# A change to a kernel

A Trainium2 kernel in raw Bass. Each change is traced through the code before it is run; then its result is given, and at the end why.

## The inputs

From the reference program:

~~~python
D_MODEL = 1024
BATCH = 1
SEQ = 256
DEPTH = 2
GRID_W = 64
CTX_LEN = 256
N_MIXERS = 4
Q_BLOCK = 128
ROPE_BASE = 10000.0
EPS = 1e-6
NEG_INF = -1e30
GQA_HEADS = 16
GQA_KV_HEADS = 4
GQA_HEAD_DIM = 64
MLA_HEADS = 16
MLA_NOPE_DIM = 64
MLA_ROPE_DIM = 32
MLA_V_DIM = 64
MLA_Q_LORA = 384
MLA_KV_LORA = 256
DIFF_HEADS = 8
DIFF_HEAD_DIM = 64
NA_HEADS = 16
NA_HEAD_DIM = 64
NA_ROWS = 8
NA_COLS = 16
NA_QROWS = Q_BLOCK // GRID_W
FFN_DIM = 2816
N_EVEN = (DEPTH + 1) // 2
N_ODD = DEPTH // 2
MIX_WIDTH = 1024
A_GROUPS = 4
A_GROUP_DIM = 128
A_WIDTH = A_GROUPS * A_GROUP_DIM
CHUNK = 128
SGU_LN_EPS = 1e-5
B_HEADS = 8
B_HEAD_DIM = 64
B_WIDTH = B_HEADS * B_HEAD_DIM
DECAY_LORA = 64
ICLR_LORA = 64
GATE_LORA = 128
B_IN = 3 * B_WIDTH + DECAY_LORA + ICLR_LORA + GATE_LORA
RWKV_GN_EPS = 64e-5
IN0 = 2 * A_WIDTH + B_IN
C_HEADS = 8
C_KV_HEADS = 2
C_GROUP = C_HEADS // C_KV_HEADS
C_HEAD_DIM = 64
C_WIDTH = C_HEADS * C_HEAD_DIM
KV_WIDTH = C_KV_HEADS * C_HEAD_DIM
N_BRANCH = 3
def setup_inputs(seed=0):
    out = dict(first_inputs(seed))
    for name, value in second_inputs(seed + 1).items():
        if name != "x":
            out[name + "_2"] = value
    return out
def setup_inputs(seed=0):
    import zlib
    import numpy as np
    out = dict(_drawn_inputs(seed))
    spreads = {}
    factors = {'norm1_g': 5.851,
     'gqa_q_norm_g': 8.0,
     'gqa_k_norm_g': 8.0,
     'mla_q_norm_g': 8.0,
     'mla_kv_norm_g': 8.0,
     'rwkv_w2_2': 4.327,
     'nsa_cmp_pos_k_2': 19.951,
     'moe_router_b_2': 3.997,
     'sgu_ln_b_2': 7.167,
     'rwkv_gn_b_2': 2.767}
    for name, (base, spread) in spreads.items():
        noise = np.random.default_rng([zlib.crc32(name.encode()), seed]).standard_normal(out[name].shape)
        drawn = base * np.exp(spread * noise) if base else spread * noise
        out[name] = jnp.asarray(drawn.astype(out[name].dtype))
    for name, factor in factors.items():
        out[name] = (out[name] * factor).astype(out[name].dtype)
    return out
~~~

## The kernel

This version passes the check below. Parts that the changes do not touch are left out, as marked.

~~~python
import math
from contextlib import ExitStack
import numpy as np
import concourse.bass as bass
from concourse import mybir
F32 = mybir.dt.float32
F32R = mybir.dt.float32r
ALU = mybir.AluOpType
ACT = mybir.ActivationFunctionType
AX = mybir.AxisListType.X
SQRT = "sqrt_and_others"
SLOT = 2048
# ... lines 13 to 27 left out
    def did(self, name, *events):
        self.n[name] = self.n.get(name, 0) + 1
        for ev in events:
            assert ev not in self.events, ev
            self.events[ev] = (name, self.n[name])
        return self.sem(name), 1
# ... lines 34 to 39 left out
    def at(self, *ev):
        if self.known is None:
            return None, 1
        return self.known[ev]
    def last(self, name):
        return name, self.n[name]
class Lane:
    def __init__(self, e, S):
        self.e, self.S, self.past = e, S, {}
    def wait_ge(self, name, v):
        if name is not None and self.past.get(name, 0) < v:
            self.e.wait_ge(self.S.sem(name), v)
            self.past[name] = v
# ... lines 53 to 60 left out
    def act(self, out, in_, func, **kw):
        return self.e.activation(out, in_, func, **kw)
    def stt(self, out, in0, s, in1, op0, op1):
        return self.e.scalar_tensor_tensor(out=out, in0=in0, scalar=s, in1=in1, op0=op0, op1=op1)
    def tt(self, out, in0, in1, op):
        return self.e.tensor_tensor(out, in0, in1, op)
    def ts(self, out, in0, s1, s2, op0, op1=None):
        if op1 is None:
            return self.e.tensor_scalar(out, in0, s1, None, op0)
        return self.e.tensor_scalar(out, in0, s1, s2, op0, op1)
    def cp(self, out, in_):
        return self.e.tensor_copy(out, in_)
    def recip(self, out, in_):
        return self.e.reciprocal(out, in_)
    def rmax(self, out, in_, negate=None):
        return self.e.tensor_reduce(out, in_, AX, ALU.max, negate=negate)
    def rsum(self, out, in_):
        return self.e.tensor_reduce(out, in_, AX, ALU.add)
    def memset(self, out, v):
        return self.e.memset(out, v)
    def scan(self, out, d0, d1):
        return self.e.tensor_tensor_scan(out, d0, d1, 0.0, ALU.mult, ALU.add)
# ... lines 83 to 88 left out
        self.chunk, self.unit, self.at, self.cn, self.ends = chunk, unit, at, cn, False
# ... lines 90 to 140 left out
        c, at, _, fill = self.units[u]
# ... lines 142 to 184 left out
    for half in range(2):
# ... lines 186 to 196 left out
        half = rot // 2
# ... lines 198 to 267 left out
        layer, m, half = JOBS[n][s // 2]
# ... lines 269 to 286 left out
    def ffn_up(names, idx, tiles, after=None):
# ... lines 288 to 323 left out
    for half in range(2):
# ... lines 325 to 340 left out
    for half in range(2):
# ... lines 342 to 419 left out
def col3(ap, n):
    return ap.rearrange("p (a o) -> p a o", o=1).broadcast_to([ap.shape[0], ap.shape[1], n])
# ... lines 422 to 438 left out
def program(nc, ctx, known):
    S = Signals(nc, ctx, known)
    did, at, landed, last = S.did, S.at, S.landed, S.last
# ... lines 442 to 458 left out
    R1, R2 = home("R1", 12288), home("R2", 12288)
# ... lines 460 to 462 left out
    SC, SCP, SM = sb("SC", 16), sb("SCP", 272)[:, :].rearrange("p (k n) -> p k n", n=34), sb("SM", 320)
# ... lines 464 to 497 left out
    ROOT, RT = SM[:, 32:40], SM[:, 40:48]
# ... lines 499 to 521 left out
    def bank(*label):
        return ps[known["bank", label] if known else 0]
# ... lines 524 to 574 left out
        both = N == 512
# ... lines 576 to 597 left out
        before = [i for i in range(k) if square_slot(n, i) == square_slot(n, k)]
# ... lines 599 to 602 left out
    def squares_pool(g, c):
# ... lines 604 to 606 left out
        for k in range(1, n["added"]):
# ... lines 608 to 610 left out
            g.tt(total, total, square_of(n, k), ALU.add).then_inc(*did("added", ("sa", c, k)))
# ... lines 612 to 615 left out
    def raw_high_act(a, c, k):
# ... lines 617 to 619 left out
        a.act(RAW[c][0][:, k, :], n["src"](k), ACT.Identity, scale=n["gain"](k, 0)).then_inc(*did("raw_hi", ("rh", c, k)))
# ... lines 621 to 642 left out
    def roots_dve(v, c):
        v.wait_ge(*at("rs", c))
        v.cp(RSB, bank("rs", c)[:, 0:256]).then_inc(*did("roots", ("rsb", c)))
# ... lines 646 to 667 left out
    def first_sums_dve(v):
        for q in range(1, 4):
            for i in (q - 1, q) if q == 1 else (q,):
                v.wait_ge(*at("sq4", i))
            v.tt(R1[:, 0:1024], R1[:, 0:1024], R1[:, 1024 * q:1024 * q + 1024], ALU.add).then_inc(*did("added_dve"))
            v.wait_ge(*last("added_dve"))
        v.tt(R1[:, 0:512], R1[:, 0:512], R1[:, 512:1024], ALU.add).then_inc(*did("added_dve", ("sq8",)))
# ... lines 675 to 700 left out
    def scale_dve(v, c, k, s):
# ... lines 702 to 705 left out
        if n["shift"] and not by_dve(c, k):
            v.tt(d, n["src"](k)[:, o:o + w], bank("rs", c)[:, o:o + w], ALU.mult).then_inc(*did("normed"))
            v.wait_ge(*last("normed"))
            v.ts(d, d, n["gain"](k, s), n["shift"](k, s), ALU.mult, ALU.add).then_inc(*did("normed", ("nx", c, k, s)))
# ... lines 710 to 712 left out
    def low_dve(v, c, k, s):
# ... lines 714 to 717 left out
        if n["shift"]:
            t = v.stt(HLO[:, k, z], n["dst"](k)[:, o:o + w], n["shift"](k, s), HHI[:, k, z], ALU.add, ALU.subtract)
# ... lines 720 to 795 left out
    def gains_dve(v):
# ... lines 797 to 800 left out
        v.ts(GF[:, 1:16:2], g, 1.0 / 1024, None, ALU.mult).then_inc(*did("start"))
# ... lines 802 to 878 left out
    def ada_out_dve(v, layer, m):
# ... lines 880 to 884 left out
        v.tt(o, bank("ada", layer, m)[:, 0:16].rearrange("p (j s) -> p j s", s=2), bias, ALU.add).then_inc(
            *did("mod", ("mod0", layer, m)))
        if m in (1, 4):
# ... lines 888 to 891 left out
            v.stt(go, o, 1.0, gb, ALU.add, ALU.mult).then_inc(*did("mod", ("mod", layer, m)))
# ... lines 893 to 921 left out
    def ada_job_dve(v, n):
# ... lines 923 to 925 left out
        for i, (layer, m, half) in enumerate(JOBS[n]):
            o = MOD[:, layer, 16 * m + 8 * half:16 * m + 8 * half + 8].rearrange("p (j s) -> p j s", s=2)
            adab = vcols["ada_b", (layer,)] + 8 * m + 4 * half
            t = v.tt(o, rows[:, :, 2 * i:2 * i + 2], col3(VEC[:, adab:adab + 4], 2), ALU.add)
        t.then_inc(*did("mod", ("mod0", n // 6, n % 6)))
        last_mod = ("mod0", n // 6, n % 6)
        for layer, m, half in JOBS[n]:
            if m in (1, 4):
# ... lines 934 to 937 left out
                v.stt(go, o, 1.0, col3(VEC[:, gb:gb + 4], 2), ALU.add, ALU.mult).then_inc(*did("mod", ("gains", layer, m, half)))
# ... lines 939 to 941 left out
    def ada_step_dve(v, j):
# ... lines 943 to 949 left out
        for kk in range(2):
# ... lines 951 to 956 left out
            for half in range(2):
# ... lines 958 to 962 left out
                if k == 0:
                    t = v.ts(a, w[:, sl], c, None, ALU.mult)
                else:
                    name_, value = last("ada_acc")
                    v.wait_ge(name_, value - 1)
                    t = v.stt(a, w[:, sl], c, a, ALU.mult, ALU.add)
# ... lines 969 to 976 left out
        for half in range(2):
# ... lines 978 to 986 left out
    def residual_dve(v, key, j, t0, N, gates, needs=()):
# ... lines 988 to 991 left out
        if gates is None:
            v.tt(x[:, j, t0:t0 + N], b[:, 0:N], x[:, j, t0:t0 + N], ALU.add).then_inc(*did("x", ("x", key, j)))
            return
        cols = gates(j)
        for i, (o, n, g) in enumerate(cols):
            t = v.stt(x[:, j, o:o + n], b[:, o - t0:o - t0 + n], g, x[:, j, o:o + n], ALU.mult, ALU.add)
# ... lines 998 to 1001 left out
    def out_pe(pe, key, st, N, X, needs, c, before=None, step=None):
# ... lines 1003 to 1032 left out
    def out_act(a, st, c, nxt, after=None):
# ... lines 1034 to 1047 left out
    class Ffn:
# ... lines 1049 to 1058 left out
        def up_act(self, a, j, half):
# ... lines 1060 to 1064 left out
            a.act(self.u(j, half), bank("up", self.key, j, half)[:, 0:self.N], ACT.Identity,
                  scale=V("ffn_conv_w", (self.layer, 1), c), bias=V("ffn_conv_b", (self.layer,), c)).then_inc(
                *did("conv_mid", ("mid", self.key, j, half)))
        def up_dve(self, v, j, half):
# ... lines 1069 to 1073 left out
            v.stt(u3[:, :, 1:256], p3[:, :, 0:255], V("ffn_conv_w", (self.layer, 0), c), u3[:, :, 1:256],
                  ALU.mult, ALU.add).then_inc(*did("conv_taps"))
            v.wait_ge(*last("conv_taps"))
            v.stt(u3[:, :, 0:255], p3[:, :, 1:256], V("ffn_conv_w", (self.layer, 2), c), u3[:, :, 0:255],
                  ALU.mult, ALU.add).then_inc(*did("conv_taps", ("tap", self.key, j, half)))
# ... lines 1079 to 1149 left out
        for half in range(2):
# ... lines 1151 to 1166 left out
        for half in range(2):
# ... lines 1168 to 1212 left out
    mx = SM[:, 0:32].rearrange("p (a n) -> p a n", n=8)
    class Attention:
        def __init__(self, key, heads, nk, items, q_ap, k_ap, v_ap, scale, PB, PT, out, parts, ready, values, own=None):
            self.key, self.nk, self.q, self.k, self.v = key, nk, q_ap, k_ap, v_ap
            self.scale, self.PB, self.PT, self.out, self.parts = scale, PB, PT, out, parts
# ... lines 1218 to 1220 left out
        def scores_pe(self, pe, i):
            pr, q0, nq, nk = self.items[i]
            bs = [take(pe, ("S", self.key, i, z), ("exp", self.key, i, z)) for z in range(2)]
# ... lines 1224 to 1230 left out
        def max_dve(self, v, i):
# ... lines 1232 to 1234 left out
            if i >= 2:
                v.wait_ge(*at("exp", self.key, i - 2, 1))
            for z in range(2):
                v.rmax(m[:, nq * z:nq * z + nq], rows3(bank("S", self.key, i, z)[:, :], 128 * nk), negate=True).then_inc(
                    *did("softmax"))
            v.wait_ge(*last("softmax"))
# ... lines 1241 to 1243 left out
            else:
                t = v.ts(m, m, self.scale, None, ALU.mult)
            t.then_inc(*did("softmax", ("max", self.key, i)))
# ... lines 1247 to 1249 left out
        def exp_act(self, a, i):
            pr, q0, nq, nk = self.items[i]
            m, sm = mx[:, i % 2, :], mx[:, 2 + i % 2, :]
# ... lines 1253 to 1255 left out
            for z in range(2):
                for q in range(nq):
                    c = nq * z + q
                    scale = self.own(q0 + q, slice(2 * pr + z, 2 * pr + z + 1)) if self.own else self.scale
                    t = a.act(self.p(i, z, q), bank("S", self.key, i, z)[:, 128 * nk * q:128 * nk * q + 128 * nk], ACT.Exp,
                              scale=scale, bias=m[:, c:c + 1], accum_out=sm[:, c:c + 1])
                t.then_inc(*did("exp", ("exp", self.key, i, z)))
        def normalise_dve(self, v, i):
            pr, q0, nq, nk = self.items[i]
            sm = mx[:, 2 + i % 2, :]
            v.wait_ge(*at("exp", self.key, i, 1))
            v.recip(sm[:, 4:4 + 2 * nq], sm[:, 0:2 * nq]).then_inc(*did("softmax"))
            v.wait_ge(*last("softmax"))
            for z in range(2):
                for q in range(nq):
                    t = v.ts(self.p(i, z, q), self.p(i, z, q), sm[:, 4 + nq * z + q:5 + nq * z + q], None, ALU.mult)
            t.then_inc(*did("softmax", ("weights", self.key, i)))
# ... lines 1273 to 1282 left out
        def copy(self, e, i, z):
# ... lines 1284 to 1287 left out
            t = e.act(d, s, ACT.Copy) if z else e.cp(d, s)
# ... lines 1289 to 1327 left out
    GK = SM[:, 48:64].rearrange("p (i n) -> p i n", n=4)
# ... lines 1329 to 1360 left out
        after = [[(gqa_sum_pe, 8), (gqa_sum_pe, 9), (gqa_sum_pe, 0), (gqa_sum_pe, 1), (gqa_rope_pe, 0), (gqa_rope_pe, 1)],
                 [(gqa_spread_pe, 8), (gqa_spread_pe, 9), (gqa_sum_pe, 2), (gqa_rope_pe, 2)],
                 [(gqa_rope_pe, 8), (gqa_rope_pe, 9), (gqa_sum_pe, 3), (gqa_rope_pe, 3)],
                 [(gqa_sum_pe, 4), (gqa_rope_pe, 4)], [(ada_turn_pe, 2), (gqa_sum_pe, 5), (gqa_rope_pe, 5)],
                 [(gqa_sum_pe, 6), (gqa_rope_pe, 6)]]
# ... lines 1366 to 1390 left out
    def gqa_act(a):
        def out(m):
# ... lines 1393 to 1395 left out
            a.act(g_dst(m), bank("gq", m)[:, :], ACT.Identity, scale=V("gqa_q_norm_g" if m < 8 else "gqa_k_norm_g", (0,))).then_inc(
# ... lines 1397 to 1425 left out
    def gqa_rope_dve(v, m):
# ... lines 1427 to 1432 left out
        v.tt(d, d, t, ALU.add).then_inc(*did("qk", ("gfin", m)))
    def gqa_dve(v):
# ... lines 1435 to 1454 left out
        for t4 in range(4):
            v.wait_ge(*at("gv", t4))
            v.cp(gVT[:, t4, :], bank("gv", t4)[:, 0:256]).then_inc(*did("v_copy", ("gvt", t4)))
            if t4 == 0:
# ... lines 1459 to 1462 left out
                v.ts(RQ, RQ, 0.125, None, ALU.mult).then_inc(*did("qk", ("rq",)))
# ... lines 1464 to 1537 left out
    def mla_rope_dve(v, j):
# ... lines 1539 to 1544 left out
        v.tt(d, d, t, ALU.add).then_inc(*did("qk", ("mrope", j)))
# ... lines 1546 to 1574 left out
        for half in range(2):
# ... lines 1576 to 1624 left out
        for half in range(2):
            hi_units(a, st.ahead[26 + half])
    def mla_dve(v):
# ... lines 1628 to 1630 left out
        for m in range(3):
            v.wait_ge(*at("mq_in", m))
            v.cp(mCQ[:, m, :], bank("mq_in", m)[:, 0:256]).then_inc(*did("latent", ("mcq", m)))
        for m in range(2):
            lo_units(v, st.ahead[4 + m])
            v.wait_ge(*at("mk_in", m))
            v.cp(mCK[:, m, :], bank("mk_in", m)[:, :]).then_inc(*did("latent", ("mck", m)))
        recip_dve(v, 3)
        v.wait_ge(*at("mk_in", 2))
        v.cp(mKR[0:32, :], bank("mk_in", 2)[96:128, :]).then_inc(*did("latent", ("mck", 2)))
# ... lines 1641 to 1663 left out
        for pr in range(8):
            lo_units(v, st.ahead[18 + pr])
            for hd in (2 * pr, 2 * pr + 1):
                t = v.cp(mK[64:96, hd, :], mKR[0:32, :])
        t.then_inc(*did("latent", ("mkrope",)))
        v.wait_ge(*at("mqr", 3))
        for half in range(2):
            lo_units(v, st.ahead[26 + half])
            for t4 in range(4):
                v.wait_ge(*at("mv_up", half, t4))
                v.cp(mVT[:, t4, 512 * half:512 * half + 512], bank("mv", half, t4)[:, :]).then_inc(
# ... lines 1675 to 1690 left out
    SNM, SRS, OMK, KRT = SM[:, 64:72], SM[:, 72:80], SM[:, 264:268], SM[:, 268:284]
    EC = SM[:, 112:116]
    MID = SM[:, 96:104].rearrange("p (f c) -> p f c", c=2)
    NMID = SM[:, 104:112].rearrange("p (f c) -> p f c", c=2)
    CE = -math.exp(-0.5)
# ... lines 1696 to 1812 left out
    def rwkv_in_act(a):
        def gate():
# ... lines 1815 to 1827 left out
            a.act(SRS, SRS, ACT.Sqrt, scale=1.0 / 128, bias=V("#1e-5", None)).then_inc(*did("root", ("sroot",)))
# ... lines 1829 to 1852 left out
        def keys():
# ... lines 1854 to 1858 left out
            for f in range(4):
                t = a.act(KH[:, f, :], AA[:, f, :], ACT.Identity, scale=V("rwkv_k_a_2", (0,), f), bias=OMK[:, f:f + 1])
# ... lines 1861 to 1863 left out
        def exponents():
            a.wait_ge(*at("ec0"))
            a.act(EC, EC, ACT.Exp, scale=CE).then_inc(*did("decay", ("ec",)))
            for f in range(4):
# ... lines 1868 to 1872 left out
                for c in range(2):
                    sl = slice(128 * c, 128 * c + 128)
                    a.act(EXS[f % 2][0][:, sl], LL[:, f, c, 0:128], ACT.Exp, scale=CE, bias=NMID[:, f, c:c + 1])
                    a.act(EXS[f % 2][1][:, sl], LL[:, f, c, 1:129], ACT.Exp, scale=CE, bias=NMID[:, f, c:c + 1])
                    t = a.act(EXS[f % 2][2][:, sl], LL[:, f, c, 1:129], ACT.Exp, scale=-CE, bias=MID[:, f, c:c + 1])
# ... lines 1878 to 1887 left out
    def rwkv_in_dve(v):
        v.ts(OMK, VEC[:, vcols["rwkv_k_a_2", (0,)]:vcols["rwkv_k_a_2", (0,)] + 4], -1.0, 1.0, ALU.mult, ALU.add).then_inc(
            *did("kk", ("omk",)))
        def gate():
            for c in range(2):
# ... lines 1893 to 1896 left out
                v.ts(m, m, -1.0 / 128, None, ALU.mult).then_inc(*did("centre", ("smean", c)))
# ... lines 1898 to 1902 left out
            for c in range(2):
                for g in range(4):
                    i = 4 * c + g
                    t = v.ts(sVN[c][:, g, :], sVN[c][:, g, :], SNM[:, i:i + 1], SRS[:, i:i + 1], ALU.add, ALU.mult)
# ... lines 1907 to 1914 left out
            v.tt(sTB, rows3(bank("stb")[:, :], 128), sBS, ALU.add).then_inc(*did("gate", ("stb",)))
            yield
            v.wait_ge(*at("stb"))
            for g in range(4):
                v.wait_ge(*at("sg", g))
                sc = SQ[:, g % 2, 0:256]
                v.stt(rows3(sc, 128), rows3(bank("sg", g)[:, 0:256], 128), V("sgu_ln_g_2", (0,), g), row3(sTB[:, g, :], 2),
                      ALU.mult, ALU.add).then_inc(*did("gate", ("sgb", g)))
# ... lines 1923 to 1925 left out
        def group(n, m):
# ... lines 1927 to 1929 left out
            v.stt(PBm[:, m, :], dif[n % 2], V("rwkv_mu_2", (0,), m), raw_t[n % 2][:, 1:257], ALU.mult, ALU.add).then_inc(
                *did("mixed", ("pm", m)))
        def low_rank():
# ... lines 1933 to 1941 left out
            for f in range(4):
                yield
                v.wait_ge(*at("g2", f))
                v.cp(G[:, f, :], bank("g2", f)[:, 0:256]).then_inc(*did("gate", ("low", "g2", f)))
        def keys():
            for f in range(4):
                v.wait_ge(*at("pm", 4 + f))
                v.ts(KK[:, f, :], KP(f), V("rwkv_k_k_2", (0,), f), None, ALU.mult).then_inc(*did("kk", ("kk", f)))
# ... lines 1950 to 1953 left out
            v.ts(KRT, KRT, 1e-12, None, ALU.max).then_inc(*did("kk"))
# ... lines 1955 to 1963 left out
        def exponents():
            v.wait_ge(*last("scan"))
            v.ts(MID, LL[:, :, :, 64], CE, None, ALU.mult)
            v.ts(NMID, LL[:, :, :, 64], -CE, None, ALU.mult).then_inc(*did("decay_mid", ("mid",)))
            v.tt(EC, LL[:, :, 0, 128], LL[:, :, 0, 64], ALU.subtract).then_inc(*did("decay_mid"))
            v.wait_ge(*last("decay_mid"))
            v.tt(EC, EC, LL[:, :, 1, 64], ALU.add).then_inc(*did("decay_mid", ("ec0",)))
# ... lines 1971 to 2110 left out
    def solve_act(a):
# ... lines 2112 to 2119 left out
        for c in range(2):
# ... lines 2121 to 2140 left out
            for g in range(2):
                a.wait_ge(*at("lz", c, 6, g))
                a.act(MZF[0:64, 4 * g:4 * g + 4, 64:128], rows3(bank("lz", c, 6, g)[0:64, 0:256], 64), ACT.Copy, scale=-1.0).then_inc(
# ... lines 2144 to 2154 left out
            a.act(NU, bank("nu", c)[:, :], ACT.Copy, scale=-1.0).then_inc(*did("rhs", ("nu", c)))
    def solve_dve(v):
# ... lines 2157 to 2186 left out
        for c in range(2):
# ... lines 2188 to 2210 left out
            v.cp(Y[:, :, lo_of(c):lo_of(c) + 128], rows3(bank("y", c)[:, :], 128)).then_inc(*did("grams", ("y", c)))
            if c == 0:
# ... lines 2213 to 2217 left out
                for hd in range(8):
                    f, o = hd // 2, 64 * (hd % 2)
                    t = v.ts(M0[o:o + 64, hd, :], b[o:o + 64, 64 * f:64 * f + 64], EC[o:o + 64, f:f + 1], None, ALU.mult)
# ... lines 2221 to 2241 left out
    OS = SM[:, 284:300].rearrange("p (c n) -> p c n", c=2)
# ... lines 2243 to 2250 left out
    def centre_dve(v, c):
        y = Y[:, :, of_chunk(c)]
        v.wait_ge(*at("om", c))
        v.stt(y, rows3(bank("om", c)[:, :], 128), -1.0 / 64, y, ALU.mult, ALU.add).then_inc(*did("outs", ("oc", c)))
# ... lines 2255 to 2283 left out
    def gate_out_dve(v, c):
        v.wait_ge(*at("on", c))
        for f in range(4):
            y = Y[:, f, of_chunk(c)]
            t = v.stt(y, y, V("rwkv_gn_b_2", (0,), f), BO[:, f, of_chunk(c)], ALU.add, ALU.add)
# ... lines 2289 to 2426 left out
    KS, KW = rows3(R1[:, 2048:2560], 256), rows3(R1[:, 2560:3072], 256)
    KC, VC, KST, KWT = (R1[:, 3072 + 256 * i:3328 + 256 * i] for i in range(4))
# ... lines 2429 to 2434 left out
    KCM, VCM = R1[:, 10896:10926], R1[:, 10928:11056]
    TP = [R1[:, 11056 + 256 * i:11312 + 256 * i] for i in range(2)]
    HP, SEL = R1[:, 11568:12080].rearrange("p (i n) -> p i n", i=2), CR[:, 1088:1120]
    GL = SM[:, 120:168]
    GV = GL.rearrange("p (q n) -> p q n", q=2)
    nperm, ncos, nsin = CR[:, 0:128], CR[:, 128:384], CR[:, 384:640]
    FEAT = [KC, VC, KST, KWT] + [QN[:, j, :] for j in range(4)]
    ROT = [(2, KST, KST), (3, KWT, KWT)] + [(4 + j, QN[:, j, :], QR[:, j, :]) for j in range(4)]
# ... lines 2443 to 2490 left out
    def compress_out_pe(pe):
        pe.wait_ge(*at("hc"))
        for i in range(2):
            b = take(pe, ("z2", i), ("cm", i))
            for g in range(2 if i else 1):
                for m in range(2):
# ... lines 2497 to 2502 left out
                    end = m == 1 and g == i
                    ev = (closes(p) if g == i else ()) + ((("z2", i),) if end else ())
                    if ev:
                        t.then_inc(*did("group", *ev))
    def conv_pe(pe):
        for j in range(4):
            if j == 3:
                nsa_scores_pe(pe, 0)
            for q in range(3):
                project_group(pe, L["conv"], 3 * j + q, ("cv", j, q), ("cvc", j, q), 256, hx(256, 256), normed(9))
                g = 3 * j + q
                if g < 6:
                    nsa_rot_pe(pe, g)
                if g < 4:
                    compress_pe(pe, g // 2, g % 2)
                if g == 4:
                    compress_turn_pe(pe)
                if g == 5:
                    compress_out_pe(pe)
                if g == 9:
                    nsa_scores_pe(pe, 1)
    def nsa_in_act(a):
        st = L["o_in"]
        for i in range(8):
            if i:
                hi_units(a, st.ahead[i])
            if i < 4:
                continue
            a.wait_ge(*at("np", i))
            a.act(FEAT[i], bank("np", i)[:, 0:256], ACT.Copy).then_inc(*did("features", ("feat", i)))
        hi_units(a, st.ahead[8])
        a.wait_ge(*at("d_cr", "nsa"))
        a.act(IDR, ident, ACT.Copy).then_inc(*did("masks"))
        a.act(MASKS[:, 0:128], CR[:, 640:768], ACT.Copy).then_inc(*did("masks"))
        a.act(MASKS[:, 128:256], CR[:, 640:768], ACT.Copy).then_inc(*did("masks"))
        a.act(MASKS[:, 256:286], CR[:, 1024:1054], ACT.Copy).then_inc(*did("masks"))
        a.act(MASKS[:, 288:544], CR[:, 768:1024], ACT.Copy).then_inc(*did("masks"))
        a.act(MASKS[:, 544:800], CR[:, 768:1024], ACT.Copy).then_inc(*did("masks", ("masks",)))
        for c in range(2):
            a.wait_ge(*at("nt", c))
            a.act(VST[:, :, c, :], bank("nt", c)[:, 0:256].rearrange("p (i n) -> p i n", i=2), ACT.Copy).then_inc(
                *did("features"))
            a.act(GL[:, 24 * c:24 * c + 24], bank("nt", c)[:, 256:280], ACT.Sigmoid).then_inc(*did("features", ("tok_n", c)))
    def compress_act(a, i):
        a.wait_ge(*at("z1", i))
        a.act(HP[:, i, :], bank("z1", i)[:, 0:256], ACT.Copy).then_inc(*did("gelu", ("hp", i)))
    def compress_gelu_act(a):
        a.wait_ge(*at("zt"))
        a.act(HC, bank("zt")[:, 0:128].rearrange("p (i m n) -> p i m n", i=2, m=2), ACT.Gelu_apprx_tanh).then_inc(
            *did("gelu", ("hc",)))
    def conv_act(a):
        for j in range(4):
            for q in range(3):
                hi_units(a, L["conv"].ahead[3 * j + q])
                a.wait_ge(*at("cv", j, q))
                a.act(PARTS3[q][:, j, :], bank("cv", j, q)[:, 0:256], ACT.Copy).then_inc(*did("features", ("cvc", j, q)))
                if (j, q) in ((0, 1), (1, 0)):
                    compress_act(a, j)
                if (j, q) == (1, 1):
                    compress_gelu_act(a)
                if (j, q) == (3, 0):
                    nsa_exp_act(a, 0)
            a.wait_ge(*at("cvout", j))
            a.act(HHI[:, 4 + j, 0:256], h[:, 4 + j, 0:256], ACT.Copy).then_inc(*did("h_hi", ("oh", 4 + j)))
    def nsa_in_dve(v):
        st = L["o_in"]
        for i in range(4):
            late_dve(v, 9, i, FEAT[i], ("np", i))
        for i in range(4, 8):
            lo_units(v, st.ahead[i])
        lo_units(v, st.ahead[8])
        compress_dve(v)
    def nsa_rot_dve(v, i):
        f, src, dst = ROT[i]
        v.wait_ge(*at("nrot", i))
        v.tt(TP[i % 2], bank("nr", i)[:, 0:256], nsin, ALU.mult).then_inc(*did("qk", ("nsin", i)))
        v.tt(dst, src, ncos, ALU.mult).then_inc(*did("qk"))
        v.wait_ge(*last("qk"))
        v.tt(dst, dst, TP[i % 2], ALU.add).then_inc(*did("qk", ("nrope", i)))
    def nsa_keys_dve(v):
# ... lines 2583 to 2590 stand in the diff
            v.memset(ZP[i][:, :, 30:32], 0.0)
        for i, src in enumerate((KC, VC)):
            v.wait_ge(*at("late", 9, i))
            for g in range(2):
                v.cp(Z2[i][0:64, g, :], src[64 * g:64 * g + 64, :])
                t = v.cp(Z2[i][64:128, g, 0:255], src[64 * g:64 * g + 64, 1:256])
            t.then_inc(*did("windows"))
            v.wait_ge(*last("windows"))
            pos = vcols[("nsa_cmp_pos_k_2", "nsa_cmp_pos_v_2")[i], (0,)]
            for g in range(2):
                for j in range(0, 16, 8):
                    z = Z2[i][:, g, :].rearrange("p (n j t) -> p j n t", j=8, t=2)[:, :, j // 8:j // 8 + 15, 0]
                    t = v.tt(ZP[i][:, j:j + 8, 15 * g:15 * g + 15], z, col3(VEC[:, pos + j:pos + j + 8], 15), ALU.add)
# ... lines 2604 to 2610 stand in the diff
        v.memset(ZC[:, :, 0:2], 0.0).then_inc(*did("short_conv"))
        for j in range(4):
            if j == 2:
                compress_out_dve(v)
            for q in range(3):
                lo_units(v, L["conv"].ahead[3 * j + q])
                if j < 2:
                    nsa_rot_dve(v, 3 * j + q)
            if j == 1:
                nsa_keys_dve(v)
            if j == 3:
                nsa_max_dve(v, 0)
                nsa_normalise_dve(v, 0)
            o = h[:, 4 + j, 0:256]
            v.wait_ge(*at("cvc", j, 2))
            v.tt(ZC[:, j, 2:258], CG[:, j, :], HD[:, j, :], ALU.mult).then_inc(*did("short_conv"))
            v.wait_ge(*last("short_conv"))
            v.ts(o, ZC[:, j, 2:258], V("conv_w_2", (0, 2), j), None, ALU.mult).then_inc(*did("short_conv"))
            v.wait_ge(*last("short_conv"))
            v.stt(o, ZC[:, j, 1:257], V("conv_w_2", (0, 1), j), o, ALU.mult, ALU.add).then_inc(*did("short_conv"))
            v.wait_ge(*last("short_conv"))
            v.stt(o, ZC[:, j, 0:256], V("conv_w_2", (0, 0), j), o, ALU.mult, ALU.add).then_inc(*did("short_conv"))
            v.wait_ge(*last("short_conv"))
            v.tt(o, o, BG[:, j, :], ALU.mult).then_inc(*did("short_conv", ("cvout", j)))
    def conv_pool(g):
        for j in range(4):
            g.wait_ge(*at("oh", 4 + j))
            g.tt(HLO[:, 4 + j, 0:256], h[:, 4 + j, 0:256], HHI[:, 4 + j, 0:256], ALU.subtract).then_inc(
# ... lines 2639 to 2647 stand in the diff
        pr, tile = i // 2, i % 2
        n = 128 + 128 * tile
        if i == 0:
            for ev in (("nkd",), ("tok_n", 1), ("cm", 0), ("cm", 1), ("masks",)):
                pe.wait_ge(*at(*ev))
        pe.wait_ge(*at("nrope", 2 + pr))
        bs = [take(pe, ("nS", i, z), ("nexpz", i, z)) for z in range(2)]
        for z in range(2):
            pe.mm(bs[z][:, 0:512] if tile else bs[z][:, 0:286], IDR, MASKS[:, 288:800] if tile else MASKS[:, 0:286],
                  True, False)
        for br in range(2):
            for z in range(2):
                o = 64 * z
                t = pe.mm(bs[z][:, n * br:n * br + n], QR[o:o + 64, pr, 128 * tile:128 * tile + 128],
                          NK[br][o:o + 64, pr // 2, 0:n], False, tile == 1 and br == 1)
        if tile == 0:
            for q in range(2):
                for z in range(2):
                    o, g = 64 * z, pr // 2
                    t = pe.mm(bs[z][:, 256 + 15 * q:271 + 15 * q], QN[o:o + 64, pr, 128 * q:128 * q + 128],
                              KCM[o:o + 64, 15 * g:15 * g + 15], False, q == 1)
# ... lines 2669 to 2708 stand in the diff
            v.tt(zb3(cm, 30), zb3(cm, 30), row3(CR[:, 1056:1086], 2), ALU.mult).then_inc(*did("softmax"))
            v.wait_ge(*last("softmax"))
            v.rsum(sm[:, 4:8], zb3(cm, 15)).then_inc(*did("softmax"))
            v.wait_ge(*last("softmax"))
            v.ts(sm[:, 4:8], sm[:, 4:8], 1e-30, None, ALU.max).then_inc(*did("softmax"))
            v.wait_ge(*last("softmax"))
        w = 4 if tile else 8
        v.recip(sm[:, 8:8 + w], sm[:, 0:w]).then_inc(*did("softmax"))
        v.wait_ge(*last("softmax"))
        gates = GV[:, tile, 6 * pr:6 * pr + 6].rearrange("p (z c) -> p z c", c=3)[:, :, 1:3]
        t = v.tt(zb3(sm[:, 8:12], 2), zb3(sm[:, 8:12], 2), gates, ALU.mult)
        if tile == 0:
            gates = GV[:, :, 6 * pr:6 * pr + 6].rearrange("p q (z c) -> p z q c", c=3)[:, :, :, 0]
            t = v.tt(zb3(sm[:, 12:16], 2), zb3(sm[:, 12:16], 2), gates, ALU.mult)
        t.then_inc(*did("softmax"))
        v.wait_ge(*last("softmax"))
        if tile == 0:
            v.tt(zb3(cm, 15), zb3(cm, 15), col3(sm[:, 12:16], 15), ALU.mult)
# ... lines 2727 to 2733 stand in the diff
            for c in range(4):
                if tile == 0 and half:
                    t = pe.transpose(b[0:15, 128 * c:128 * c + 128], pb[:, 512 + 15 * c:527 + 15 * c], ident)
                else:
                    o = 512 * half + 128 * c
                    t = pe.transpose(b[:, 128 * c:128 * c + 128], pb[:, o:o + 128], ident)
            t.then_inc(*did("turned", ("nturned", i, half)))
    def nsa_copy(e, i, half):
        rows = slice(0, 15) if half and i % 2 == 0 else slice(0, 128)
        e.wait_ge(*at("nturned", i, half))
        if i >= 2:
            e.wait_ge(*at("npv", i - 2))
        d, s = nPT[i % 2][rows, 512 * half:512 * half + 512], bank("nT", i, half)[rows, :]
        t = e.act(d, s, ACT.Copy) if half else e.cp(d, s)
        t.then_inc(*did("turned_act" if half else "turned_dve", ("npt", i, half)))
    nO = [None]
    def nsa_values_pe(pe, i):
        pr, tile = i // 2, i % 2
        g, pt = pr // 2, nPT[tile]
        if tile == 0:
            nO[0] = take(pe, ("nO", pr), ("nout", pr))
            keep(bank_of["nO", pr])
        for half in range(2):
            pe.wait_ge(*at("npt", i, half))
        if tile == 0:
            for z in range(2):
                pe.mm(nO[0][64 * z:64 * z + 64, 0:256], VCM[0:15, 64 * g:64 * g + 64], pt[0:15, 512 + 256 * z:768 + 256 * z],
                      True, False)
        for br in range(2):
            for kt in range(1 + tile):
                for z in range(2):
                    o = 512 * z + 256 * br + 128 * kt if tile else 256 * z + 128 * br
                    t = pe.mm(nO[0][64 * z:64 * z + 64, 128 * tile:128 * tile + 128], VS[br][:, kt, 64 * g:64 * g + 64],
                              pt[:, o:o + 128], False, (tile, br, kt) == (1, 1, 1))
        t.then_inc(*did("values", ("npv", i)))
        if tile:
            give(bank_of["nO", pr])
    def nsa_out_act(a, pr):
        a.wait_ge(*at("npv", 2 * pr + 1))
        a.act(h[:, pr, 0:256], bank("nO", pr)[:, 0:256], ACT.Copy).then_inc(*did("att_out", ("nout", pr)))
        a.wait_ge(*at("nout", pr))
        a.act(HHI[:, pr, 0:256], h[:, pr, 0:256], ACT.Copy).then_inc(*did("h_hi", ("oh", pr)))
    def nsa_pe(pe):
        for i in range(1, 10):
            if i < 7:
                nsa_scores_pe(pe, i + 1)
            if 1 <= i <= 8:
                nsa_turn_pe(pe, i - 1)
            if i >= 2:
                nsa_values_pe(pe, i - 2)
    def nsa_act(a):
        for i in range(11):
            if 1 <= i < 8:
                nsa_exp_act(a, i)
            if 2 <= i < 6:
                hi_units(a, L["o_out"].first[i - 2:i - 1])
            if 2 <= i < 10:
                nsa_copy(a, i - 2, 1)
            if i >= 4 and i % 2 == 0:
                nsa_out_act(a, i // 2 - 2)
    def nsa_dve(v):
        for i in range(1, 10):
            if i < 8:
                nsa_max_dve(v, i)
            if 2 <= i <= 8:
                nsa_normalise_dve(v, i - 1)
            if i >= 2:
                nsa_copy(v, i - 2, 0)
    def nsa_pool(g):
        lo_units_pool(g, L["o_out"].first)
        for f in range(4):
            g.wait_ge(*at("oh", f))
            g.tt(HLO[:, f, 0:256], h[:, f, 0:256], HHI[:, f, 0:256], ALU.subtract).then_inc(
                *did("h_lo_pool", ("ol", f)))
    def o_done(k):
        return [("ol", k)]
    W4 = R2[:, 9216:9600]
    lg, gg, mk, pos = (rows3(W4[:, 16 * i:16 * i + 16], 8) for i in range(4))
    oh1, oh2, tmp = (rows3(W4[:, 64 + 16 * i:80 + 16 * i], 8) for i in range(3))
    rm, RB = W4[:, 112:124], W4[:, 128:136]
    order8 = row3(CR[:, 384:392], 2)
    before, SEL8 = CR[:, 256:384], CR[:, 392:400]
# ... lines 2816 to 2847 left out
    def router_act(a):
# ... lines 2849 to 2856 left out
        a.act(rm[:, 2:4], rm[:, 2:4], ACT.Exp).then_inc(*did("exp", ("gap_exp",)))
    def router_dve(v):
# ... lines 2859 to 2861 left out
        def top(src, oh, mcol):
            step(v.rmax, mcol, src)
            step(v.tt, oh, src, col3(mcol, 8), ALU.is_equal)
            step(v.tt, oh, oh, order8, ALU.mult)
            step(v.rmax, rm[:, 6:8], oh)
            step(v.tt, oh, oh, col3(rm[:, 6:8], 8), ALU.is_equal)
# ... lines 2868 to 2870 left out
        v.tt(lg, rows3(bank("router")[:, 0:16], 8), row3(RB, 2), ALU.add).then_inc(*did("route", ("logits",)))
        v.wait_ge(*last("route"))
        top(lg, oh1, rm[:, 0:2])
        step(v.stt, tmp, oh1, -1e30, lg, ALU.mult, ALU.add)
        top(tmp, oh2, rm[:, 2:4])
        v.tt(mk, oh1, oh2, ALU.add).then_inc(*did("route", ("two",)))
# ... lines 2877 to 2879 left out
        step(v.cp, pos, rows3(bank("place")[:, 0:16], 8))
# ... lines 2881 to 2883 left out
        step(v.rmax, rm[:, 8:9], bank("place")[:, 16:24])
        v.cp(FLAG[:, :], rm[:, 8:9]).then_inc(*did("flag", ("flag",), ("flag0",)))
    def tokens_low(v, c):
        for half in range(2):
# ... lines 2888 to 2891 left out
    def gates_dve(v):
# ... lines 2893 to 2896 left out
        step(v.ts, rm[:, 4:6], rm[:, 2:4], 1.0, None, ALU.add)
        step(v.recip, rm[:, 4:6], rm[:, 4:6])
        step(v.tt, rm[:, 2:4], rm[:, 2:4], rm[:, 4:6], ALU.mult)
        step(v.tt, oh1, oh1, col3(rm[:, 4:6], 8), ALU.mult)
        step(v.tt, oh2, oh2, col3(rm[:, 2:4], 8), ALU.mult)
        v.tt(gg, oh1, oh2, ALU.add).then_inc(*did("route", ("gates",)))
        v.wait_ge(*at("gates_hi"))
        v.tt(GGP[1], gg, GGP[0], ALU.subtract).then_inc(*did("route", ("weights",)))
    GP = R2[:, 7680:7688]
    def of_pair(e):
        return slice(128 * (e % 2), 128 * (e % 2) + 128)
    def places_dve(v, r, e):
        if e >= 2:
            v.wait_ge(*at("placed", r, e // 2 - 1))
        for c in range(2):
            t = v.ts(PPR[:, c, of_pair(e)], CR[:, CAP * r:CAP * r + 128], pos[:, c, e:e + 1], mk[:, c, e:e + 1],
# ... lines 2913 to 3019 left out
    def experts_act(a, r):
# ... lines 3021 to 3060 left out
        def down(e):
            if e == 7:
                turn(7, 2)
            for half in range(2):
# ... lines 3065 to 3069 left out
                a.act(YSP[0][:, e % 2, 512 * half:512 * half + 512], bank("mdown", r, e, half)[:, :], ACT.Copy,
                      scale=GP[:, e:e + 1]).then_inc(*did("y_out", ("yhi", r, e, half)))
        experts(up, nothing, gather, down)
    def experts_dve(v, r):
# ... lines 3074 to 3076 left out
        def gather(p):
# ... lines 3078 to 3082 left out
            for kk in range(4):
                v.wait_ge(*at("gxlo", r, p, kk))
                v.cp(XSP[1][:, 2 * kk:2 * kk + 2, :], rows3(bank("gxlo", r, p, kk)[:, :], 256)).then_inc(
# ... lines 3086 to 3116 left out
        def scatter(n):
            for q in range(4):
# ... lines 3119 to 3122 left out
                v.tt(xx, rows3(bank("sc", r, n, q)[:, :], 256), xx, ALU.add).then_inc(*did("x", ("sx", r, n, q)))
# ... lines 3124 to 3297 left out
    def vector(v):
# ... lines 3299 to 3301 left out
        v.cp(SCP[:, :, 2:4], rows3(SC, 2)).then_inc(*did("start", ("scp",)))
# ... lines 3303 to 3426 left out
    for n, at, fills in F.pieces:
# ... lines 3428 to 3460 left out
~~~

## The check

Each version is built for the chip and then run in the instruction-level simulator with its race detector on. The run must end, and the outputs must be finite and agree with the reference within bounds. A version can fail by a data race, a semaphore race, a deadlock, NaN or inf, wrong values, a read of memory that it has not written, or a refusal by the build. The simulator fills memory that was never written with NaN and refuses most reads of bytes that still belong to an earlier tile.

## Change 1, to the kernel above

~~~diff
--- before.py
+++ after.py
@@ -2583,8 +2583,8 @@
         v.wait_ge(*at("nrope", 1))
         for g in range(2):
             for half in range(2):
-                v.cp(KS[64 * half:64 * half + 64, g, :], KST[64 * g:64 * g + 64, :])
-                t = v.cp(KW[64 * half:64 * half + 64, g, :], KWT[64 * g:64 * g + 64, :])
+                v.ts(KS[64 * half:64 * half + 64, g, :], KST[64 * g:64 * g + 64, :], 0.125, None, ALU.mult)
+                t = v.ts(KW[64 * half:64 * half + 64, g, :], KWT[64 * g:64 * g + 64, :], 0.125, None, ALU.mult)
         t.then_inc(*did("qk", ("nkd",)))
     def compress_dve(v):
         for i in range(2):
@@ -2604,7 +2604,7 @@
             t.then_inc(*did("windows", ("zp", i)))
     def compress_out_dve(v):
         v.wait_ge(*at("z2", 0))
-        v.cp(KCM, bank("z2", 0)[:, 0:30]).then_inc(*did("windows", ("cm", 0)))
+        v.ts(KCM, bank("z2", 0)[:, 0:30], 0.125, None, ALU.mult).then_inc(*did("windows", ("cm", 0)))
         v.wait_ge(*at("z2", 1))
         v.cp(VCM[0:15, :], bank("z2", 1)[0:15, 0:128]).then_inc(*did("windows", ("cm", 1)))
     def conv_dve(v):
@@ -2639,9 +2639,9 @@
                 *did("h_lo_pool", ("ol", 4 + j)))
     IDR = over("IDR", "R2", 4096, 128, F32R)[:, :]
     MASKS = over("MASKS", "R2", 4224, 800, F32R)[:, :]
-    nPB = [R2[:, 0:576], R2[:, 576:1600]]
+    nPB = [R2[:, 0:576], R2[:, 576:1600], R2[:, 5024:5600], R2[:, 5600:6624]]
     nPT = [R2[:, 1600:2624], R2[:, 2624:3648]]
-    NK, NST = (KS, KW), SM[:, 168:232].rearrange("p (a n) -> p a n", a=4)
+    NK, NST = (KS, KW), SM[:, 168:296].rearrange("p (a n) -> p a n", a=8)
     def zb3(ap, n):
         return ap.rearrange("p (z n) -> p z n", n=n)
     def nsa_scores_pe(pe, i):
@@ -2669,40 +2669,41 @@
         t.then_inc(*did("scores", ("nscores", i)))
     def nsa_max_dve(v, i):
         tile = i % 2
-        m, n = NST[:, tile, :], 128 + 128 * tile
+        m, pb, n = NST[:, i % 4, :], nPB[i % 4], 128 + 128 * tile
         v.wait_ge(*at("nscores", i))
-        if i >= 2:
-            v.wait_ge(*at("nexp", i - 2))
-            v.wait_ge(*at("nturned", i - 2, 1))
+        if i >= 4:
+            v.wait_ge(*at("nexp", i - 4))
+            v.wait_ge(*at("nturned", i - 4, 1))
         for z in range(2):
+            if tile == 0:
+                v.rmax(m[:, 4 + 2 * z:6 + 2 * z], zb3(bank("nS", i, z)[:, 256:286], 15), negate=True)
             t = v.rmax(m[:, 2 * z:2 * z + 2], zb3(bank("nS", i, z)[:, 0:2 * n], n), negate=True)
-            if tile == 0:
-                t = v.rmax(m[:, 4 + 2 * z:6 + 2 * z], zb3(bank("nS", i, z)[:, 256:286], 15), negate=True)
-        t.then_inc(*did("softmax"))
-        v.wait_ge(*last("softmax"))
-        t = v.ts(m[:, 0:4], m[:, 0:4], 0.125, None, ALU.mult)
+        t.then_inc(*did("softmax", ("nmax", i)))
         if tile == 0:
+            v.wait_ge(*at("nmax", i))
             for z in range(2):
-                t = v.tt(zb3(nPB[0][:, 512 + 30 * z:542 + 30 * z], 15), zb3(bank("nS", i, z)[:, 256:286], 15),
+                t = v.tt(zb3(pb[:, 512 + 30 * z:542 + 30 * z], 15), zb3(bank("nS", i, z)[:, 256:286], 15),
                          col3(m[:, 4 + 2 * z:6 + 2 * z], 15), ALU.add)
-        t.then_inc(*did("softmax", ("nmax", i)))
+            t.then_inc(*did("softmax", ("nshort", i)))
     def nsa_exp_act(a, i):
         tile = i % 2
-        m, sm, n = NST[:, tile, :], NST[:, 2 + tile, :], 128 + 128 * tile
+        m, sm, pb, n = NST[:, i % 4, :], NST[:, 4 + i % 4, :], nPB[i % 4], 128 + 128 * tile
         a.wait_ge(*at("nmax", i))
         for z in range(2):
             for br in range(2):
                 c = 2 * z + br
-                t = a.act(nPB[tile][:, n * c:n * c + n], bank("nS", i, z)[:, n * br:n * br + n], ACT.Exp, scale=0.125,
+                if tile == 0 and br:
+                    a.wait_ge(*at("nshort", i))
+                t = a.act(pb[:, n * c:n * c + n], bank("nS", i, z)[:, n * br:n * br + n], ACT.Exp,
                           bias=m[:, c:c + 1], accum_out=sm[:, c:c + 1])
             t.then_inc(*did("exp", ("nexpz", i, z)))
         if tile == 0:
-            a.act(nPB[0][:, 512:572], nPB[0][:, 512:572], ACT.Exp, scale=0.125).then_inc(*did("exp", ("nexp", i)))
+            a.act(pb[:, 512:572], pb[:, 512:572], ACT.Exp).then_inc(*did("exp", ("nexp", i)))
         else:
             S.events["nexp", i] = S.events["nexpz", i, 1]
     def nsa_normalise_dve(v, i):
         pr, tile = i // 2, i % 2
-        sm, pb, n = NST[:, 2 + tile, :], nPB[tile], 128 + 128 * tile
+        sm, pb, n = NST[:, 4 + i % 4, :], nPB[i % 4], 128 + 128 * tile
         cm = pb[:, 512:572]
         v.wait_ge(*at("nexp", i))
         if tile == 0:
@@ -2727,7 +2728,7 @@
         z = zb3(pb[:, 0:4 * n], n)
         v.tt(z, z, col3(sm[:, 8:12], n), ALU.mult).then_inc(*did("softmax", ("nweights", i)))
     def nsa_turn_pe(pe, i):
-        tile, pb = i % 2, nPB[i % 2]
+        tile, pb = i % 2, nPB[i % 4]
         pe.wait_ge(*at("nweights", i))
         for half in range(2):
             b = take(pe, ("nT", i, half), ("npt", i, half))
~~~

### Trace

1. The diff, hunk by hunk.
- `nsa_keys_dve`: the copies into `KS`, `KW` become `ts` multiplies by 0.125; event `nkd` unchanged.
- `compress_out_dve`: `KCM` is written as bank `z2`,0 times 0.125.
- `nPB` grows to four buffers, adding R2 columns 5024:5600 and 5600:6624. `NST` grows from `SM[168:232]` (a=4) to `SM[168:296]` (a=8).
- `nsa_max_dve`: slot `i % 4`, waits moved from i-2 to i-4, `rmax` order swapped, scaling `ts` removed, `nmax` raised after the `rmax` group, new event `nshort`.
- `nsa_exp_act`: slot `i % 4`, `scale=0.125` removed, new wait on `nshort`.
- `nsa_normalise_dve`, `nsa_turn_pe`: slot `i % 4`.

2. Arithmetic. Before: exp(0.125·s − 0.125·max). After: all three key sets carry the factor, so s' = 0.125·s exactly (a power of two), and exp(s' − max') is the same value. The mask, added by `pe.mm(..., IDR, MASKS...)`, is no longer scaled, so it acts eight times as strongly; its value is not printed. A row masked throughout in the short block is multiplied by `CR[:, 1056:1086]` afterwards and floored at 1e-30. The printed readers of `KS`, `KW`, `KCM` are the score matmuls only, and values use `VS`, `VCM`. The numbers agree.

3. Legality. `ts` with an immediate reads `KST[64g:64g+64]` and writes partitions `64*half`, with one SBUF input as the copy had. For `KCM` it has one PSUM input and an SBUF output, both allowed for VectorE. `SM` has 320 columns, so 296 fits; `R2` has 12288, so 6624 fits. 128 columns over a=8 give 16 per row, as before.

4. New aliases. `MASKS` ends at 4224+800 = 5024, where `nPB[2]` begins, with no overlap. `W4` (9216) and `GP` (7680) lie above 6624. Other tenants of R2 5024:6624 are in lines left out. `NST` rows 4 to 7 are SM 232:248, 248:264, 264:280, 280:296. Row 6 covers `OMK` (264:268) and part of `KRT` (268:284); row 7 covers the rest of `KRT` and `OS` (284:300). These belong to the RWKV stage. The NSA scores depend on `normed(9)` projections, and whether they descend from the last reads of `OMK`, `KRT`, `OS` rests on unprinted lines. Each new row is written before it is read: `rmax` writes `m`, `accum_out` writes `sm[0:4]`, `rsum` writes `sm[4:8]`, `recip` writes `sm[8:8+w]`.

5. Reuse of the four slots, i = 0..7.
- i=0..3 are first uses, with no wait.
- i=4 overwrites `m` row 0 and `pb[512:572]` of slot 0. `nexp`,0 covers ScalarE's bias reads and `nturned`,0,1 covers the transposes that read `pb`.
- ScalarE's writes to `pb` and `sm` row 4 follow `nmax`,4, which is raised after those waits. `nturned`,0 follows `nweights`,0, hence normalise 0.
- i=7 waits on `nexp`,3, aliased to `nexpz`,3,1, and on `nturned`,3,1.
Slot reuse is closed by these two waits.

6. Same-engine read after write. The tile-0 adds read `m[4+2z:6+2z]` after `v.wait_ge(*at("nmax", i))`. `nmax` rides on the last `rmax`, VectorE's queue being strict FIFO. The short exp reads `pb[512:572]` after the `nshort` wait, made at z=0, br=1. Both are ordered.

7. PSUM banks `nS`,i,z for tile 0 (i = 0, 2, 4, 6). Does anything keep ScalarE and VectorE off the same bank?
- Before: `nmax` was raised on the last add, so every VectorE read of both banks was done before any exp began.
- After: `nmax`,i is raised on the last `rmax`. VectorE then runs `v.tt(..., zb3(bank("nS", i, z)[:, 256:286], 15), ...)` for z=0 and z=1, and only then raises `nshort`.
- ScalarE passes `a.wait_ge(*at("nmax", i))` and enters z=0, br=0. The test `if tile == 0 and br:` is false for br=0, so no `nshort` wait precedes it. It reads `bank("nS", i, 0)[:, 0:128]` on all 128 partitions.
- VectorE's add for z=0 reads `bank("nS", i, 0)[:, 256:286]`, the same bank, all 128 partitions, released by the same increment.
For i=0: ScalarE reaches `nsa_exp_act(a, 0)` at (j,q)=(3,0) and VectorE runs `nsa_max_dve(v, 0)` at j=3, after its `lo_units`. The add waits on nothing from ScalarE, since `nexp`,0 is awaited only later in `nsa_normalise_dve`. The exp waits on nothing after the add. The Trainium skill, "PSUM — Partial Sum Buffer", states that two engines on one bank and quadrant at once raise a collision error, a ScalarE read against a VectorE read included, even on disjoint columns, and that colliding readers mostly get wrong data. Both accesses here are reads of different columns, which that rule still forbids. The pair is unordered and both start from one semaphore value.

8. Bank z=1. ScalarE first touches it at z=1, br=0, after the `nshort` wait at z=0, br=1. `nshort` rides on the z=1 add, so that bank is clear. The release `nexpz`,i,z comes after the same wait, so TensorE's reuse through `take` cannot meet the adds. Only bank z=0 is exposed. Tile 1 has no adds.

9. Deadlock. VectorE order in `nsa_dve`: max i, normalise i-1, copy i-2. Its waits are weaker than before, apart from the wait on its own `nmax`. ScalarE's new wait on `nshort`,i needs only the adds, which need `nmax`,i. No cycle arises. Semaphore `softmax` has one incrementing engine and increments stay in queue order, so each wait value names one instruction.

10. Removed waits. `nexp`,i-2 and `nturned`,i-2,1 guarded the two-slot reuse, now four deep. `nsa_copy` keeps its own `nturned`,i,half and `npv`,i-2 waits, so `nPT` stays protected.

11. Weighing. Values, shapes and slot reuse hold, and no cycle exists. The aliases in step 4 are a possible fault that the printed lines do not decide. The fault shown by printed lines is step 7: the br=0 exp and the z=0 add read bank `nS`,i,0 with no order between them, on every even i, first at i=0. The forecast is a failure by PSUM bank conflict, reported as a data race.

Verdict before the run: it fails with a data race (chance of passing: 17 in 100).

### Result

The version failed with a data race.

~~~text
PsumBankConflict: PSUM bank conflict (core 0): Activation READ(ps4) and the earlier DVE READ(ps4) both use PSUM bank 4, partitions 0-31, and nothing orders them: the earlier instruction is DVE instruction #1530 and engine Activation is only synchronized with DVE instructions through #1529.
Prior Instruction I-23079 : DVE TensorTensor wait:S[s_softmax]>=201 out=[dt.float32@R2_set+512:[[12288, 128], [1, 30]]] in=[dt.float32@ps4_set+256:[[512, 128], [1, 30]], dt.float32@SM_set+172:[[320, 128], [1, 2], [0, 15]]] op=AluOpType.add 
Current Instruction I-18372 : ACT Activation wait:S[s_softmax]>=201 out=[dt.float32@R2_set:[[12288, 128], [1, 128]], dt.float32@SM_set+232:[[320, 128], [1, 1]]] in=[dt.float32@ps4_set:[[512, 128], [1, 128]], dt.float32@SM_set+168:[[320, 128], [1, 1]], 1, 0] func=ActivationFunctionType.Exp 
~~~

## Trying a fix

Step 7 found it: the ScalarE `Exp` over `ps4` from column 0 and the VectorE add (#1530) at `ps4` +256 both wait only for `s_softmax` 201, while synchronization reaches #1529. Before its first bank read, ScalarE must wait for `nshort`; the `and br` test skips that wait.

~~~diff
--- before.py
+++ after.py
@@ -2693,5 +2693,5 @@
             for br in range(2):
                 c = 2 * z + br
-                if tile == 0 and br:
+                if tile == 0:
                     a.wait_ge(*at("nshort", i))
                 t = a.act(pb[:, n * c:n * c + n], bank("nS", i, z)[:, n * br:n * br + n], ACT.Exp,
~~~

For every even i, the first exp now follows both short adds, so neither `nS` bank is read by two engines at once. The adds need nothing from that exp, so no cycle arises, and no count changes. What remains is what this fault may have hidden: unprinted tenants of R2 5024:6624, and the wider `NST` over `OMK`, `KRT` and `OS`. Those are likely retired earlier, which makes a pass more likely than not. Chance of passing: 77 in 100.

The patched version passed the check.

The pass confirms that the ordering closes the reported fault, and that the unprinted tenants and wider `NST` raised no other in this check; the patched version was not run on a chip. It cures the fault, giving up any overlap of the first exp with the adds. "ScalarE must wait for `nshort`" is too narrow: raising `nmax` after the adds would also order it. A `nshort` event on each add would let bank z=0 start before the z=1 add.

## Why change 1 failed

The deciding rule is in the Trainium skill, "PSUM — Partial Sum Buffer": two engines on one bank and quadrant at once collide, read against read and disjoint columns included. In the kernel before the change, `nmax` for even i rode on the last add, which kept the exps behind all VectorE reads of both banks. A chip would be harmed whenever the two reads overlap: collision error and, mostly, wrong data (not run on a chip).

The trace in hindsight. Step 7 decided it. One detail of step 4 is inexact: row 7 (280:296) covers `OS` only in 284:296, not to 300.

Steps 2 and 4 rested on left-out lines: the mask value, the other tenants of R2 5024:6624, and the order against `OMK`, `KRT`, `OS`. The patched version keeps the same `NST`, `nPB` and unscaled mask, so these raise no fault in the simulator's check.

To carry over. When an event that releases another engine is moved earlier in a sequence of PSUM accesses, list the accesses left after it and check that the other engine's accesses to the same bank and quadrant are ordered against them, before or after, even where both only read disjoint columns.
